# A change to a kernel

A Trainium2 kernel in raw Bass for eight cores. Each change is traced through the code before it is run; then its result is given, and at the end why.

## The inputs

From the reference program:

~~~python
D_MODEL = 1024
BATCH = 16
SEQ = 256
DEPTH = 1
DEC_BATCH = 2
DEC_SEQ = 1024
PAST_LEN = 512
GRID_W = 64
GLA_HEADS = 4
GLA_DK = 64
GLA_DV = 128
GLA_QK = GLA_HEADS * GLA_DK
GLA_WIDTH = GLA_HEADS * GLA_DV
GLA_GATE_RANK = 16
GLA_GATE_TEMP = 16.0
GLA_CHUNK = 64
DIFF_HEADS = 4
DIFF_DH = 64
DIFF_DV = 2 * DIFF_DH
DIFF_QK = DIFF_HEADS * 2 * DIFF_DH
DIFF_WIDTH = DIFF_HEADS * DIFF_DV
MIX_WIDTH = GLA_WIDTH + DIFF_WIDTH
ROPE_PAIRS = DIFF_DH // 4
ROPE_BASE = 10000.0
Q_BLOCK = 128
EPS = 1e-6
PROJ_SIZES = (GLA_QK, GLA_QK, GLA_WIDTH, GLA_GATE_RANK, GLA_GATE_RANK, DIFF_QK, DIFF_QK, DIFF_WIDTH, MIX_WIDTH)
PROJ_WIDTH = 3616
def setup_inputs(seed: int = 0) -> dict:
    key = jax.random.key(seed)
    ks = jax.random.split(key, 19)
    def nrm(k, shape, s):
        return s * jax.random.normal(k, shape, jnp.float32)
    return {
        'x_prompt': nrm(ks[0], (BATCH, SEQ, D_MODEL), 1.0),
        'x_sample': nrm(ks[1], (DEC_BATCH, DEC_SEQ, D_MODEL), 1.0),
        'cache_diff_k': nrm(ks[2], (DEC_BATCH, DEPTH, PAST_LEN, DIFF_HEADS, 2, DIFF_DH), 1.0),
        'cache_diff_v': nrm(ks[3], (DEC_BATCH, DEPTH, PAST_LEN, DIFF_HEADS, DIFF_DV), 1.0),
        'state_gla_fwd': nrm(ks[4], (DEC_BATCH, DEPTH, GLA_HEADS, GLA_DK, GLA_DV), 1.0),
        'state_gla_bwd': nrm(ks[5], (DEC_BATCH, DEPTH, GLA_HEADS, GLA_DK, GLA_DV), 1.0),
        'c': nrm(ks[6], (DEC_BATCH, D_MODEL), 1.0),
        'c_ctx': nrm(ks[7], (D_MODEL,), 1.0),
        'norm_gain': 1.0 + nrm(ks[8], (DEPTH, D_MODEL), 0.02),
        'w_mod': nrm(ks[9], (DEPTH, D_MODEL, 3 * D_MODEL), D_MODEL ** -0.5),
        'b_mod': nrm(ks[10], (DEPTH, 3 * D_MODEL), 0.02),
        'w_in': nrm(ks[11], (DEPTH, D_MODEL, PROJ_WIDTH), D_MODEL ** -0.5),
        'w_gla_alpha': nrm(ks[12], (DEPTH, 2, GLA_GATE_RANK, GLA_QK), GLA_GATE_RANK ** -0.5),
        'b_gla_alpha': 1.0 + nrm(ks[13], (DEPTH, 2, GLA_QK), 0.5),
        'diff_lambda': nrm(ks[14], (DEPTH, 4, DIFF_DH), 0.1),
        'gla_head_gain': 1.0 + nrm(ks[15], (DEPTH, GLA_DV), 0.02),
        'diff_head_gain': 1.0 + nrm(ks[16], (DEPTH, DIFF_DV), 0.02),
        'w_out': nrm(ks[17], (DEPTH, MIX_WIDTH, D_MODEL), MIX_WIDTH ** -0.5),
        'final_gain': 1.0 + nrm(ks[18], (D_MODEL,), 0.02),
    }
~~~

## The kernel

This version passes the check below. Parts that the changes do not touch are left out, as marked.

~~~python
import math
from contextlib import ExitStack
import numpy as np
import concourse.bass as bass
import concourse.mybir as mybir
from concourse.bass_utils import run_bass_kernel_spmd
F32 = mybir.dt.float32
BF16 = mybir.dt.bfloat16
AF = mybir.ActivationFunctionType
ALU = mybir.AluOpType
AX = mybir.AxisListType
N_CORES = 8
D = 1024
EPS = 1e-6
NTOK = 1536
NTILE = 12
PROJ = 3616
LAM_INIT = 0.2
SCALE_GLA = 0.125
SCALE_ATT = 0.125
C_LF01, C_LB01, C_LF16, C_LB16, C_MSF16, C_MSB16, C_ID, C_R, C_ONES, C_ONES16 = [i * 128 for i in range(10)]
C_TM = 10 * 128
NCONST = 10 * 128 + 4
M_DIR, M_DIR16, M_LR, M_SAME = 0, 6, 12, 16
NMASK = 16 + 3 * 128
SAME = {(0, 1): 0, (0, 2): 1, (1, 2): 2}
ARENA_BYTES = 207 * 1024
class Region:
    def __init__(self, arena, base, end):
        self.arena, self.base, self.cur, self.end = arena, base, base, end
    def take(self, shape, dt):
        per = 4 if dt == F32 else 2
        for s in shape[1:]:
            per *= s
        start = self.cur
        self.cur = start + (per + 31) // 32 * 32
        if self.cur > self.end:
            raise RuntimeError("region too small by %d" % (self.cur - self.end))
        v = self.arena[:, start:start + per].bitcast(dt)
        if len(shape) > 2:
            names = " ".join("d%d" % n for n in range(1, len(shape)))
            v = v.rearrange("p (%s) -> p %s" % (names, names), **{"d%d" % n: shape[n] for n in range(1, len(shape) - 1)})
        return v[0:shape[0]] if shape[0] < 128 else v
class Eng:
    def __init__(self, e, own):
        self.e, self.own, self.n, self.passed = e, own, 0, {}
    def wait_ge(self, sem, value):
        if value > self.passed.get(sem.name, 0):
            self.e.wait_ge(sem, value)
            self.passed[sem.name] = value
    def step(self, ins):
        ins.then_inc(self.own, 1)
        self.n += 1
        return self.n
def spread(main, side, lead=0):
    o, done = [], 0
    for n, it in enumerate(main):
        o += it
        if n >= lead:
            want = len(side) * (n - lead + 1) // (len(main) - lead)
            for s in side[done:want]:
                o += s
            done = want
    return o
def attention_steps():
    jobs = [(ci, h, p) for ci in range(3) for h in range(4) for p in range(1 if ci < 2 else 6)]
    steps = [[("qk",) + jobs[0], ("qk",) + jobs[1]]]
    for n, job in enumerate(jobs):
        st = [("qk",) + jobs[n + 2]] if n + 2 < len(jobs) else []
        st.append(("av",) + job)
        if job[2] == (0 if job[0] < 2 else 5):
            st.append(("ap",) + job[:2])
        steps.append(st)
    return steps
def work_order():
# ... lines 76 to 78 left out
    main = [("gq", 0, 0), ("gq", 1, 0)] + [("ab", T) for T in range(4)] + [("gq", 0, 1), ("gq", 1, 1)]
# ... lines 80 to 82 left out
    for n, it in enumerate(main):
        if it[0] == "ab":
            if it[1] < 6:
                late.setdefault(n + 2, []).append(("tr", it[1]))
            if it[1] % 2:
                late.setdefault(n + 2, []).append(("lr", it[1] // 2))
        if it == ("gv", 1):
            late.setdefault(n, []).append(("sq", 2))
        if it == ("gv", 3):
            late.setdefault(n, []).extend([("st", 2), ("rs", 2), ("xn", 2)])
        if it == ("gv", 5):
            late.setdefault(n, []).append(("h", 2))
        o += [it] + late.get(n, [])
    main, pend = [], []
    for h in range(4):
        main.append([("dq", h), ("rx", "q", h, 1)] + pend)
        pend = [("rr", "q", h, 1)]
    for h in range(4):
        main.append([("dk", h), ] + pend + [("rx", "k", h, 0), ("rx", "k", h, 1)])
        pend = []
        main.append([("dp", h), ("rr", "k", h, 0), ("rr", "k", h, 1)] + ([("tk", h - 1)] if h else []))
    main.append([("tk", 3)])
    side = [[("gz", u)] for u in (6, 7, 8, 0, 1)] + [[("gw", 8)], [("gz", 2)], [("gw", 7)], [("gz", 3)], [("gw", 6)], [("od",)],
            [("gz", 4)], [("gw", 0)], [("gz", 5)], [("gw", 1)], [("gw", 2)], [("gw", 3)], [("gw", 4)], [("gw", 5)]]
    o += spread(main, side)
    main = [[("G", 0, T)] for T in range(6)] + [[("dv", T)] for T in (8, 0, 9, 1, 10, 2, 11, 3, 4, 5, 6, 7)]
    main += [[("G", 1, T)] for T in range(6)]
    def post(T, half):
        return [[("hs", T, half)], [("hs", T + 1, half)], [("hp", T, half)], [("hp", T + 1, half)], [("ot", T, half)], [("ot", T + 1, half)]]
    steps = attention_steps()
    side = [[it] for it in (("gc", 0), ("gd", 0), ("gc", 1), ("oA",), ("ga", 0), ("gA", 0), ("gc", 2), ("ga", 1), ("gc", 3), ("gd", 1), ("go", 0),
                            ("ga", 2), ("gA", 1), ("hs", 0, 0), ("gc", 4), ("hs", 1, 0), ("ga", 3), ("hp", 0, 0), ("gc", 5), ("gd", 2), ("hp", 1, 0),
                            ("go", 1), ("gA", 2), ("ot", 0, 0), ("ga", 4), ("hs", 2, 0))]
    side += [steps[0], [("ot", 1, 0)], [("hs", 3, 0)], [("ga", 5)], [("hp", 2, 0)], steps[1], [("hp", 3, 0)], [("go", 2)], steps[2],
             [("ot", 2, 0)], [("hs", 4, 0)], steps[3], [("ot", 3, 0)], [("hs", 5, 0)], steps[4], [("hp", 4, 0)], steps[5], [("hp", 5, 0)], steps[6],
             [("ot", 4, 0)], steps[7], [("ot", 5, 0)], steps[8]]
    o += spread(main, side, 1)
    o += [("mr", 4), ("mr", 5)] + [("gb", i, nb) for i in range(2) for nb in range(2)]
    ends = post(0, 1) + [[("op", 0)], [("op", 1)], [("fs", 0)], [("fs", 1)], [("fn", 0)], [("fn", 1)]]
    ends += post(2, 1) + [[("op", 2)], [("op", 3)], [("fs", 2)], [("fs", 3)], [("fn", 2)], [("fn", 3)]]
    rest = steps[9:]
    for h in range(3):
        n = 6 * h + 6
        rest[n] = rest[n] + [("hs", "s", h)]
        rest[n + 1] = rest[n + 1] + [("hp", "s", h)]
        rest[n + 3] = rest[n + 3] + [("ot", "s", h)]
    o += spread(rest, ends)
    o += [("op", 4), ("op", 5), ("hs", "s", 3), ("hp", "s", 3), ("ot", "s", 3)]
    o += [("oq", 4), ("oq", 5), ("fs", 4), ("fs", 5), ("fn", 4), ("fn", 5)]
    return o
def evacuator(it):
    k = it[0]
    if k in ("rs", "gz", "gw", "gc", "gd", "od", "gb", "ot", "qk", "dv"):
        return "A"
    if k in ("ab", "gv", "gq", "tr", "tk", "dp"):
        return "A" if it[1] % 2 else "D"
    return "D"
NBANKS = {"st": 1, "mr": 1, "md": 1, "gq": 1, "ab": 1, "tr": 1, "lr": 1, "gv": 1, "dq": 2, "rr": 1, "gb": 1, "dk": 2, "dp": 1, "tk": 1,
          "dv": 1, "G": 1, "gz": 1, "gw": 1, "gc": 1, "gd": 1, "od": 1, "gA": 2, "oA": 2, "ga": 2, "go": 2, "ot": 1, "qk": 2, "av": 2, "op": 2}
def build_program():
    nc = bass.Bass("TRN2", target_bir_lowering=False)
    def din(name, shape):
        return nc.dram_tensor(name, list(shape), F32, kind="ExternalInput").ap()
    def dout(name, shape):
        return nc.dram_tensor(name, list(shape), F32, kind="ExternalOutput").ap()
    xT_d = din("xT", [8, 128, NTOK])
    xtm_d = din("xtm", [768, D])
    cvT_d = din("cvT", [128, 8, 2])
    gainT_d = din("gainT", [128, 8])
    wmod_d = din("wmod", [D, 3 * D])
# ... lines 153 to 175 left out
    with es:
        sems = {}
        def sem(name):
            if name not in sems:
                sems[name] = es.enter_context(nc.semaphore(name))
            return sems[name]
        P, A, V, G_, S_ = [Eng(e, sem("own_" + n)) for n, e in
                           (("pe", nc.tensor), ("act", nc.scalar), ("dve", nc.vector), ("pool", nc.gpsimd), ("sp", nc.sync))]
        ORDER = work_order()
        WHERE = {it: n for n, it in enumerate(ORDER)}
        NTH = {}
        BANKS, BEFORE, EV = {}, {}, {}
# ... lines 188 to 204 left out
        def free_banks(it):
            sets = [(b,) for b in range(8)] if NBANKS[it[0]] == 1 else [(b, b + 1) for b in (0, 2, 4, 6)]
            age = {c: max(last_read(held[b]) if b in held else -1 for b in c) for c in sets}
            c = min(sets, key=lambda c_: age[c_])
            if age[c] >= WHERE[it]:
                raise RuntimeError("no bank for %s" % (it,))
            return list(c)
        for it in ORDER:
# ... lines 213 to 228 left out
        for it in ORDER:
# ... lines 230 to 242 left out
        MM = {it: (sem("mm_" + it[0]), NTH[it]) for it in ORDER if it[0] in NBANKS}
        psum = nc.alloc_psum_tensor("psb", [128, 8, 512], F32)
        banks = [psum[:, i, :] for i in range(8)]
        def psb(it, i=0):
            return banks[BANKS[it][i]]
        def psb2(it):
            return psum[:, BANKS[it][0]:BANKS[it][0] + 2, :]
        arena = nc.alloc_sbuf_tensor("arena", [128, ARENA_BYTES], mybir.dt.uint8)
# ... lines 251 to 269 left out
        rr = [z0.take([128, 4], F32) for _ in range(2)]
# ... lines 271 to 276 left out
        def zone(n):
            r = Region(arena, z0.cur, z0.cur + n)
            z0.cur += n
            if z0.cur > ARENA_BYTES:
                raise RuntimeError("arena too small by %d" % (z0.cur - ARENA_BYTES))
            return r
        def again(z, skip=0):
            return Region(arena, z.base + skip, z.end)
        z1 = zone(4 * 1536 + 4 * 3072 + 12 * 1056)
        dqT = [z1.take([128, 768], BF16) for _ in range(4)]
        dkT = z1.take([128, 4, NTOK], BF16)
# ... lines 288 to 317 left out
        E = [t.take([128, 2, 512], BF16) for _ in range(4)]
# ... lines 319 to 329 left out
        lr_tm = [z6.take([128, 32], BF16) for _ in range(NTILE)]
        t = again(z6)
        attm = [t.take([128, 4, 256], BF16) for _ in range(3)]
        ktil = [t.take([128, 2, 2, 128], BF16) for _ in range(2)]
        sxb = [t.take([128, 4, 128], BF16) for _ in range(3)]
        t = again(z6)
        oT1 = t.take([128, 6, 4, 128], BF16)
        junk3 = t.take([128, D], F32)
        z7 = zone(26 * 1024)
        xu1 = z7.take([128, 8, 512], F32)
        t = again(z7)
        rcos = t.take([128, 1024], F32)
        rsin = t.take([128, 1024], F32)
        rx = [t.take([128, 512], BF16) for _ in range(4)]
        rt1 = [t.take([128, 512], F32) for _ in range(2)]
        rt2 = [t.take([128, 512], F32) for _ in range(2)]
        dkb = [t.take([128, 512], BF16) for _ in range(2)]
        ostage = [t.take([128, 512], F32) for _ in range(2)]
        t = again(z7)
        EB = [t.take([128, 2, 256], F32) for _ in range(2)]
        EBn = [t.take([128, 2, 256], F32) for _ in range(2)]
        qtil = [t.take([128, 2, 2, 128], BF16) for _ in range(6)]
        sx = [t.take([128, 4, 128], F32) for _ in range(3)]
        s_inb = t.take([128, 4, 128], BF16)
        t = again(z7)
        od = [t.take([128, 2, 4, 128], F32) for _ in range(2)] + [od2]
        fgain = t.take([128, D], F32)
        z8 = zone(26 * 1024)
        sqb = [z8.take([128, 8, 512], BF16) for _ in range(2)]
        t = again(z8)
        e_tm = [t.take([128, 512], F32) for _ in range(2)]
        ew = [t.take([128, 512], F32) for _ in range(2)]
        l_tm = [t.take([128, 512], BF16) for _ in range(9)]
        khat = [t.take([128, 512], BF16) for _ in range(9)]
        t = again(z8)
        s_in = t.take([128, 4, 128], F32)
        oT0 = [t.take([128, 4, 128], BF16) for _ in range(6)]
        t = again(z8, 14 * 1024)
        s0 = t.take([128, 4, 128], F32)
        t = again(z8, 8 * 1024)
        gt_bc = [t.take([128, D], F32) for _ in range(2)]
        mrow_g = t.take([2, D], F32)
        bmod_g = t.take([2, D], F32)
        xu = [xu0, xu1, xu0]
        OWN = [(0, 512), (512, 256)]
        SAMPLE = [(512, 512), (1024, 512)]
        xT_v = xT_d.rearrange("k p t -> p k t")
        WJOBS = [("win", 512), ("win", 1056), ("win", 1568), ("win", 2592), ("win", 2080), ("win", 3104), ("mod", 4), ("mod", 5)]
        WAT = {j: i for i, j in enumerate(WJOBS)}
        def wslot(job):
            i = WAT[job]
            return wbuf[i % 3], sem("d_w%d" % (i % 3)), 16 * (i // 3 + 1)
        def last(kind, *start):
            return [it for it in ORDER if it[:1 + len(start)] == (kind,) + start][-1]
        WLAST = [last("gv"), last("dq"), last("dp"), last("G", 0), last("dv"), last("G", 1), last("mr"), last("mr")]
        WLAST[2] = max(last("dp"), last("dk"), key=lambda it: WHERE[it])
        JOBS = [it for it in ORDER if it[0] == "qk"]
        RX = [it for it in ORDER if it[0] == "rx"]
        POSTS = [it[1:] for it in ORDER if it[0] == "hs"]
        OPS = [it for it in ORDER if it[0] == "op" and it[1] < 4 or it[0] == "oq"]
        ONO = {it[1]: i + 1 for i, it in enumerate(OPS)}
        PNO = {p: i for i, p in enumerate(POSTS)}
        STORES = [it for it in ORDER if it[0] in ("dp", "dv") and it[1] < 4]
        SNO = {it: i for i, it in enumerate(STORES)}
        FIRST, FIRST_MID, SECOND, SECOND_MID = range(4)
        def gla_buffers_free(e):
            e.wait_ge(sem("ropeadd"), 12)
            e.wait_ge(*MM[last("rr")])
            e.wait_ge(*MM[last("tk")])
        def first_weights_done(e):
            e.wait_ge(*MM[last("ab")])
            e.wait_ge(*MM[last("tr")])
            e.wait_ge(*MM[last("lr")])
        def sums_done(e):
            for k_ in ("gw", "gc", "gd", "od", "oA", "gA"):
                e.wait_ge(*MM[last(k_)])
        def kblock(ci, h, kb):
            if ci < 2:
                T = 2 * ci + kb
            elif kb < 4:
                return ckT[h][:, kb * 128:(kb + 1) * 128], cv1[kb][:, h, 0:129]
            else:
                T = kb
            return dkT[:, h, T * 128:(T + 1) * 128], dv1[T][:, h, 0:129]
        def pe():
            def mm(out, lhsT, rhs, start, stop):
                return nc.tensor.matmul(out, lhsT=lhsT, rhs=rhs, start=start, stop=stop)
            def h_ready(blk):
                P.wait_ge(sem("hA"), 3 * (blk + 1))
                P.wait_ge(sem("hD"), 5 * (blk + 1))
            def fm(it, wb, c0, ranges):
                for kc in range(8):
                    for ri, (t0, nt) in enumerate(ranges):
                        h_ready((t0 + nt - 1) // 512)
                        ins = mm(psb(it, ri)[:, 0:nt], wb[:, kc, c0:c0 + 128], hT[t0 // 512][:, kc, t0 % 512:t0 % 512 + nt],
                                 kc == 0, kc == 7)
                ins.then_inc(MM[it][0], 1)
            def tm(it, wb, c0, n, T):
                h_ready(T // 4)
                for kc in range(8):
                    ins = mm(psb(it)[:, 0:n], hT[T // 4][:, kc, (T % 4) * 128:(T % 4 + 1) * 128], wb[:, kc, c0:c0 + n],
                             kc == 0, kc == 7)
                ins.then_inc(MM[it][0], 1)
            ident = constb[:, C_ID:C_ID + 128]
            for it in ORDER:
# ... lines 435 to 453 left out
                elif k == "md":
# ... lines 455 to 461 left out
                    ins.then_inc(MM[it][0], 1)
                elif k == "gq":
                    P.wait_ge(sem("d_wAB"), 32)
                    fm(it, wAB, it[1] * 128, OWN[it[2]:it[2] + 1])
                elif k == "ab":
                    P.wait_ge(sem("d_wAB"), 32)
                    tm(it, wAB, 256, 288, it[1])
                elif k == "tr":
                    P.wait_ge(*EV[("ab", it[1])])
                    for j in range(2):
                        ins = mm(psb(it)[:, j * 128:(j + 1) * 128], gkb[it[1] % 3][:, j * 128:(j + 1) * 128], ident, True, True)
                    ins.then_inc(MM[it][0], 1)
                elif k == "lr":
                    q = it[1]
                    for i in range(2):
                        P.wait_ge(*EV[("ab", 2 * q + i)])
                        ins = mm(psb(it)[0:32, i * 128:(i + 1) * 128], lr_tm[2 * q + i], ident, True, True)
                    ins.then_inc(MM[it][0], 1)
                elif k in ("gv", "dp", "dv", "G"):
                    c0 = {"gv": 512, "dp": 1568, "dv": 2080}.get(k) or 2592 + it[1] * 512
                    wb, s, v = wslot(("win", c0))
                    P.wait_ge(s, v)
                    tm(it, wb, 0, 512, it[-1])
                elif k in ("dq", "dk"):
                    wb, s, v = wslot(("win", 1056 if k == "dq" else 1568))
                    P.wait_ge(s, v)
                    fm(it, wb, it[1] * 128, OWN if k == "dq" else SAMPLE)
                elif k == "rr":
                    _, kind, h, ri = it
                    n = NTH[("rx",) + it[1:]]
                    nt = 256 if kind == "q" else 512
                    P.wait_ge(sem("rxA"), n)
                    mm(psb(it)[:, 0:nt], constb[:, C_R:C_R + 128], rx[(n - 1) % 4][:, 0:nt], True, True).then_inc(MM[it][0], 1)
                elif k == "gb":
                    _, i, nb = it
                    P.wait_ge(sem("selr"), 1)
                    P.wait_ge(*EV[("mr", 5)])
                    mm(psb(it), selr[:, i, :], mrow_g[0:2, nb * 512:(nb + 1) * 512], True, True).then_inc(MM[it][0], 1)
                elif k == "tk":
                    P.wait_ge(*EV[("dp", it[1])])
                    for h in range(4):
                        ins = mm(psb(it)[:, h * 128:(h + 1) * 128], dkb[it[1] % 2][:, h * 128:(h + 1) * 128], ident, True, True)
                    ins.then_inc(MM[it][0], 1)
                elif k == "gz":
                    u = it[1]
                    P.wait_ge(sem("d_wal"), 32)
                    if u < 6:
                        P.wait_ge(*EV[("lr", u // 2)])
                        P.wait_ge(sem("lrT"), 1)
                        ins = mm(psb(it), lrT[:, u * 128:(u + 1) * 128], wal, True, True)
                    else:
                        P.wait_ge(*EV[("lr", u - 3)])
                        P.wait_ge(sem("lrTo"), 3)
                        for i in range(2):
                            t0 = (u - 6) * 256 + i * 128
                            ins = mm(psb(it)[:, i * 256:(i + 1) * 256], lrTo[:, t0:t0 + 128], walo, True, True)
                    ins.then_inc(MM[it][0], 1)
                elif k == "gw":
# ... lines 520 to 536 left out
                elif k == "gc":
                    T = it[1]
# ... lines 539 to 566 left out
                elif k == "gA":
                    p_ = it[1]
                    for i in range(2):
                        P.wait_ge(sem("khat"), NTH[("gw", 2 * p_ + i)])
                        P.wait_ge(*EV[("gv", 2 * p_ + i)])
                    for second in range(2 if p_ < 2 else 1):
                        for d in range(2):
                            T = 2 * p_ + (d ^ second)
# ... lines 575 to 579 left out
                elif k == "oA":
                    for T in range(6, NTILE):
                        P.wait_ge(*EV[("gv", T)])
                    for g_ in range(3):
                        P.wait_ge(sem("khat"), NTH[("gw", 6 + g_)])
# ... lines 585 to 591 left out
                elif k == "ga":
                    T = it[1]
# ... lines 594 to 601 left out
                elif k == "go":
                    p_ = it[1]
                    P.wait_ge(sem("sxb"), p_ + 1)
                    for i in range(2):
                        T = 2 * p_ + i
                        P.wait_ge(*EV[("ga", T)])
                        for j in range(2):
                            for hp in range(2):
                                h = 2 * j + hp
                                ob = psb(it, hp)[:, (i * 2 + j) * 128:(i * 2 + j + 1) * 128]
                                for d in range(2):
                                    mm(ob, attm[T % 3][:, hp * 2 + j, d * 128:(d + 1) * 128], gv_tm[T][:, h * 128:(h + 1) * 128], d == 0, False)
                                ds = [d for d in range(2) if p_ == 2 or d != i]
                                for d in ds:
                                    sb_ = sxb[p_] if d != i else s_inb
                                    ins = mm(ob, qtil[T][hp * 64:(hp + 1) * 64, d, j, :], sb_[hp * 64:(hp + 1) * 64, d * 2 + j, :], False, d == ds[-1])
                    ins.then_inc(MM[it][0], 1)
                elif k == "ot":
                    n = PNO[it[1:]]
                    P.wait_ge(sem("ogb"), n + 1)
                    for h in range(2 if it[1] == "s" else 4):
                        ins = mm(psb(it)[:, h * 128:(h + 1) * 128], ogb[n % 2][:, h * 128:(h + 1) * 128], ident, True, True)
                    ins.then_inc(MM[it][0], 1)
                elif k == "qk":
                    _, ci, h, p = it
                    if ci < 2:
                        P.wait_ge(*EV[("tk", 2 * ci)])
                        P.wait_ge(*EV[("tk", 2 * ci + 1)])
                        P.wait_ge(sem("dqp"), 4)
                    else:
                        P.wait_ge(sem("ropeadd"), 12)
                        P.wait_ge(sem("d_ck"), 64)
                    for i in range(2):
                        kap, _ = kblock(ci, h, 2 * p + i)
                        for m in range(2):
                            ins = mm(psb(it, m)[:, i * 256:(i + 1) * 256], kap[m * 64:(m + 1) * 64, :],
                                     dqT[h][m * 64:(m + 1) * 64, ci * 256:ci * 256 + 256], True, True)
                    ins.then_inc(MM[it][0], 1)
                elif k == "av":
                    _, ci, h, p = it
                    nkb = 2 if ci < 2 else 12
                    job = ("qk",) + it[1:]
                    P.wait_ge(*EV[job])
                    P.wait_ge(sem("dv1s"), NTILE)
                    if ci == 2:
                        P.wait_ge(sem("d_cv"), 64)
                        P.wait_ge(sem("cvs"), 4)
                    es_ = E[(NTH[job] - 1) % 4]
                    for i in range(2):
                        kb = 2 * p + i
                        _, vap = kblock(ci, h, kb)
                        if ci < 2 or kb >= 4:
                            P.wait_ge(*EV[("dv", 2 * ci + kb if ci < 2 else kb)])
                        for qb in range(2):
                            for m in range(2):
# ... lines 657 to 659 left out
                elif k == "op":
                    T = it[1]
# ... lines 662 to 673 left out
                elif k == "oq":
                    T = it[1]
                    P.wait_ge(*EV[("ot", "s", 3)])
                    for nb in range(2):
                        mm(psb(("op", T), nb), oT1[:, T, 3, :], woutb[:, 7, nb * 512:(nb + 1) * 512], False, True).then_inc(sem("op_done"), 1)
        def act():
            a = nc.scalar
            A.wait_ge(sem("d_small"), 64)
            a.activation(out=cs, in_=cvT, func=AF.Silu).then_inc(sem("cs"), 1)
            for it in ORDER:
# ... lines 684 to 687 left out
                if k == "sq":
                    b = it[1]
                    if b >= 2:
                        A.wait_ge(*MM[("st", b - 2)])
                    for hf in range(2):
                        A.wait_ge(sem("d_x%d%d" % (b, hf)), 16)
                        a.activation(out=sqb[b % 2][:, hf * 4:(hf + 1) * 4, :], in_=xu[b][:, hf * 4:(hf + 1) * 4, :],
                                     func=AF.Square).then_inc(sem("sq"), 1)
                elif k == "rs":
                    b = it[1]
                    A.wait_ge(*MM[("st", b)])
                    A.wait_ge(sem("epsb"), 1)
                    a.activation(out=rs1[b % 2], in_=psb(("st", b)), func=AF.Ln, bias=epsb, scale=1.0 / D).then_inc(EV[it][0], 1)
                    A.wait_ge(*EV[it])
                    if b >= 2:
                        A.wait_ge(sem("xn"), 2 * (b - 1))
                    a.activation(out=rstd[b % 2], in_=rs1[b % 2], func=AF.Exp, scale=-0.5).then_inc(sem("rstd"), 1)
                elif k == "h":
# ... lines 706 to 709 left out
                    for kc in (0, 3, 6):
                        a.activation(out=hT[b][:, kc, :], in_=xu[b][:, kc, :], func=AF.Identity, bias=modT[:, 0, kc, ii:ii + 1],
                                     scale=aT[:, kc, ii:ii + 1]).then_inc(sem("hA"), 1)
                    if b == 2:
                        A.wait_ge(sem("lam2"), 2)
# ... lines 715 to 719 left out
                elif k == "ab" and mine:
                    T = it[1]
# ... lines 722 to 724 left out
                    if T < 6:
                        if T >= 3:
                            A.wait_ge(*MM[("tr", T - 3)])
                        ins = a.copy(out=gkb[T % 3], in_=ps[:, 0:256])
                    ins.then_inc(EV[it][0], 1)
                elif k == "tr" and mine:
                    T = it[1]
                    a.copy(out=gkT[:, :, T * 128:(T + 1) * 128], in_=psb(it)[:, 0:256].rearrange("p (j t) -> p j t", j=2)).then_inc(EV[it][0], 1)
                elif k == "gv" and mine:
                    a.copy(out=gv_tm[it[1]], in_=psb(it)).then_inc(EV[it][0], 1)
                elif k == "rx":
                    _, kind, h, ri = it
# ... lines 737 to 739 left out
                    A.wait_ge(*MM[src])
                    A.wait_ge(sem("hD"), 10)
                    if n > 4:
                        A.wait_ge(*MM[("rr",) + RX[n - 5][1:]])
                    a.copy(out=rx[(n - 1) % 4][:, 0:nt], in_=psb(src, ri)[:, 0:nt]).then_inc(sem("rxA"), 1)
                elif k == "gb":
                    _, i, nb = it
                    sums_done(A)
                    a.copy(out=gt_bc[i][:, nb * 512:(nb + 1) * 512], in_=psb(it)).then_inc(EV[it][0], 1)
                elif k in ("dp", "dv") and mine:
                    T = it[1]
                    ps = psb(it)
                    if k == "dp":
                        if T >= 2:
                            A.wait_ge(*MM[("tk", T - 2)])
                        ins = a.copy(out=dkb[T % 2], in_=ps)
                    else:
                        ins = a.copy(out=dv1[T][:, :, 0:128], in_=ps.rearrange("p (h v) -> p h v", h=4))
                    if T < 4:
                        n = SNO[it]
                        if n >= 2:
                            A.wait_ge(sem("d_os%d" % (n % 2)), 16 * (n // 2))
                        ins = a.copy(out=ostage[n % 2], in_=ps)
                    ins.then_inc(EV[it][0], 1)
                elif k == "tk" and mine:
                    T = it[1]
                    A.wait_ge(sem("hD"), 15)
                    a.copy(out=dkT[:, :, T * 128:(T + 1) * 128], in_=psb(it).rearrange("p (h t) -> p h t", h=4)).then_inc(EV[it][0], 1)
                elif k == "G":
                    _, nb, T = it
                    A.wait_ge(*MM[it])
                    a.activation(out=Gt[:, T, nb * 512:(nb + 1) * 512], in_=psb(it), func=AF.Tanh, scale=0.5).then_inc(sem("tanh"), 1)
                elif k == "gz":
                    u = it[1]
                    n = NTH[it]
                    if n > 2:
                        A.wait_ge(sem("l"), n - 2)
                    a.activation(out=e_tm[n % 2], in_=psb(it), func=AF.Exp, scale=-1.0).then_inc(EV[it][0], 1)
                    A.wait_ge(*EV[it])
                    a.activation(out=l_tm[u], in_=e_tm[n % 2], func=AF.Ln, bias=1.0, scale=1.0).then_inc(sem("l"), 1)
# ... lines 780 to 815 left out
                elif k == "ot":
                    _, T, half = it
                    pv = psb(it).rearrange("p (h t) -> p h t", h=4)
                    if T == "s":
                        a.copy(out=oT1[:, 4:6, half, :], in_=pv[:, 0:2, :]).then_inc(EV[it][0], 1)
                    elif half == 0:
                        A.wait_ge(sem("khat"), 9)
                        a.copy(out=oT0[T], in_=pv).then_inc(EV[it][0], 1)
                    else:
                        A.wait_ge(*MM[("go", 2)])
                        a.copy(out=oT1[:, T], in_=pv).then_inc(EV[it][0], 1)
                elif k == "qk":
                    n = NTH[it] - 1
# ... lines 829 to 833 left out
                elif k == "fs":
                    T = it[1]
# ... lines 836 to 842 left out
        def dve():
            v = nc.vector
            v.memset(epsb, EPS).then_inc(sem("epsb"), 1)
            for it in ORDER:
# ... lines 847 to 863 left out
                elif k == "mt":
                    V.wait_ge(*MM[("md", 3)])
                    V.wait_ge(sem("d_small"), 64)
                    v.tensor_tensor(out=modT.rearrange("p a b c -> p (a b) c"), in0=psb(("md", 0))[:, 0:32].rearrange("p (a c) -> p a c", c=2),
# ... lines 868 to 873 left out
                elif k == "h":
# ... lines 875 to 877 left out
                    for kc in (1, 2, 4, 5, 7):
                        v.tensor_scalar(out=hT[b][:, kc, :], in0=xu[b][:, kc, :], scalar1=aT[:, kc, ii:ii + 1], scalar2=modT[:, 0, kc, ii:ii + 1],
                                        op0=ALU.mult, op1=ALU.add).then_inc(sem("hD"), 1)
                    if b == 1:
                        v.memset(lrT, 1.0).then_inc(sem("lrT"), 1)
# ... lines 883 to 915 left out
                elif k == "ab" and mine:
                    T = it[1]
# ... lines 918 to 920 left out
                    if T < 6:
                        if T >= 3:
                            V.wait_ge(*MM[("tr", T - 3)])
                        ins = v.tensor_copy(out=gkb[T % 3], in_=ps[:, 0:256])
                    ins.then_inc(EV[it][0], 1)
                elif k == "tr" and mine:
                    T = it[1]
# ... lines 928 to 940 left out
                elif k == "dq":
                    h = it[1]
                    V.wait_ge(*MM[it])
                    V.wait_ge(sem("hA"), 9)
                    v.tensor_copy(out=dqT[h][:, 0:512], in_=psb(it, 0)).then_inc(sem("dqp"), 1)
                elif k == "rx":
# ... lines 947 to 952 left out
                    if n > 2:
                        V.wait_ge(sem("ropeadd"), n - 2)
                    v.tensor_tensor(out=rt1[(n - 1) % 2][:, 0:nt], in0=psb(("d" + kind, h), ri)[:, 0:nt], in1=rcos[:, c0:c0 + nt],
                                    op=ALU.mult).then_inc(EV[it][0], 1)
                elif k == "rr":
                    _, kind, h, ri = it
                    n = NTH[("rx",) + it[1:]]
                    nt = 256 if kind == "q" else 512
                    c0 = 512 * ri if kind == "k" else 0
                    if n > 2:
                        V.wait_ge(sem("ropeadd"), n - 2)
                    v.tensor_tensor(out=rt2[(n - 1) % 2][:, 0:nt], in0=psb(it)[:, 0:nt], in1=rsin[:, c0:c0 + nt], op=ALU.mult).then_inc(EV[it][0], 1)
                elif k == "dp" and mine:
                    T = it[1]
                    ps = psb(it)
                    if T >= 2:
                        V.wait_ge(*MM[("tk", T - 2)])
                    v.tensor_copy(out=dkb[T % 2], in_=ps)
                    n = SNO[it]
                    if n >= 2:
                        V.wait_ge(sem("d_os%d" % (n % 2)), 16 * (n // 2))
                    v.tensor_copy(out=ostage[n % 2], in_=ps).then_inc(EV[it][0], 1)
                elif k == "tk" and mine:
                    T = it[1]
                    V.wait_ge(sem("hA"), 9)
                    v.tensor_copy(out=dkT[:, :, T * 128:(T + 1) * 128], in_=psb(it).rearrange("p (h t) -> p h t", h=4)).then_inc(EV[it][0], 1)
                elif k == "G":
                    _, nb, T = it
                    V.wait_ge(sem("tanh"), NTH[it])
                    g_ = Gt[:, T, nb * 512:(nb + 1) * 512]
                    v.scalar_tensor_tensor(out=g_, in0=g_, scalar=1.0, in1=psb(it), op0=ALU.add, op1=ALU.mult).then_inc(EV[it][0], 1)
                elif k == "gw":
                    u = it[1]
                    V.wait_ge(*EV[it])
                    kv = gk_tm[:, u:u + 1, :].to_broadcast([128, 2, 256]) if u < 6 else gk_tm[:, 2 * u - 6:2 * u - 4, :]
                    for T in ((u,) if u < 6 else (2 * u - 6, 2 * u - 5)):
                        V.wait_ge(*EV[("ab", T)])
                    n = NTH[it]
                    v.tensor_tensor(out=khat[u].rearrange("p (a b) -> p a b", a=2), in0=kv,
                                    in1=ew[n % 2].rearrange("p (a b) -> p a b", a=2), op=ALU.mult).then_inc(sem("khat"), 1)
                elif k == "gc":
                    T = it[1]
                    V.wait_ge(*EV[it])
                    for j in range(2):
                        for ri in range(2):
                            V.wait_ge(*EV[("gq", j, ri)])
                    v.tensor_tensor(out=qtil[T], in0=gqT[:, :, T * 128:(T + 1) * 128].unsqueeze(1).to_broadcast([128, 2, 2, 128]),
                                    in1=EB[NTH[it] % 2].rearrange("p d (j t) -> p d j t", j=2), op=ALU.mult).then_inc(sem("qt"), 1)
                elif k == "ga":
                    T = it[1]
# ... lines 1003 to 1029 left out
                    def by(kind):
                        return dd[p_][:, kind, :].unsqueeze(2).to_broadcast([128, 4, 128])
# ... lines 1032 to 1079 left out
                        V.wait_ge(sem("G"), 12)
# ... lines 1081 to 1083 left out
                        V.wait_ge(sem("G"), NTH[("G", half, T)])
# ... lines 1085 to 1104 left out
                elif k == "oq" or k == "op" and it[1] < 4:
                    T = it[1]
                    n = ONO[T]
                    ii = 0 if T < 4 else 1
                    V.wait_ge(*MM[last("G")])
                    if n > 2:
                        V.wait_ge(sem("d_y%d" % (T % 2)), 16 * ((n - 1) // 2))
                    V.wait_ge(*EV[("gb", 1, 1)])
                    for nb in range(2):
                        V.wait_ge(sem("op_done"), 2 * (n - 1) + nb + 1)
# ... lines 1115 to 1120 left out
                elif k == "fn":
                    T = it[1]
# ... lines 1123 to 1125 left out
        def pool():
            p = nc.gpsimd
            def load_weights(i):
                job = WJOBS[i]
                buf, s, _ = wslot(job)
                if i >= 3:
                    G_.wait_ge(*MM[WLAST[i - 3]])
                c0 = job[1] if job[0] == "win" else job[1] * 512
                src = win_d if job[0] == "win" else wmod_d
                p.dma_start(out=buf, in_=src[:, c0:c0 + 512].rearrange("(k p) n -> p k n", p=128)).then_inc(s, 16)
            p.dma_start(out=constb, in_=const_d).then_inc(sem("d_const"), 16)
            p.dma_start(out=maskb, in_=mask_d).then_inc(sem("d_const"), 16)
# ... lines 1138 to 1148 left out
            for it in ORDER:
                k = it[0]
                if k == "rr":
# ... lines 1152 to 1156 left out
                    G_.wait_ge(*EV[("rx",) + it[1:]])
                    G_.wait_ge(sem("hA"), 9)
                    dst = dqT[h][:, 512:768] if kind == "q" else dkT[:, h, 512 + c0:1024 + c0]
                    p.tensor_tensor(out=dst, in0=rt1[(n - 1) % 2][:, 0:nt], in1=rt2[(n - 1) % 2][:, 0:nt], op=ALU.add).then_inc(sem("ropeadd"), 1)
                elif k == "gc":
                    T = it[1]
# ... lines 1163 to 1168 left out
                    if n > 2:
                        G_.wait_ge(*MM[("ga", T - 2)])
                    G_.wait_ge(*EV[("tr", 4)])
                    G_.wait_ge(*EV[("tr", 5)])
                    p.tensor_tensor(out=ktil[T % 2], in0=gkT[:, :, T * 128:(T + 1) * 128].unsqueeze(1).to_broadcast([128, 2, 2, 128]),
                                    in1=EBn[n % 2].rearrange("p d (j t) -> p d j t", j=2), op=ALU.mult).then_inc(sem("kt"), 1)
# ... lines 1175 to 1179 left out
                    p.tensor_tensor(out=g_, in0=g_, in1=hg[:, nb:nb + 1, :].to_broadcast([128, 4, 128]), op=ALU.mult).then_inc(sem("G"), 1)
# ... lines 1181 to 1190 left out
                elif k == "fs":
                    T = it[1]
# ... lines 1193 to 1213 left out
        def sp():
# ... lines 1215 to 1225 left out
            q.dma_start(out=dlam, in_=dlam_d.partition_broadcast(128)).then_inc(sem("d_dlam"), 16)
            S_.wait_ge(sem("hA"), 3)
            S_.wait_ge(sem("hD"), 5)
            for hf in range(2):
                q.dma_start(out=xu[2][:, hf * 4:(hf + 1) * 4, :], in_=xT_v[:, hf * 4:(hf + 1) * 4, 2 * 512:3 * 512]).then_inc(sem("d_x2%d" % hf), 16)
            S_.wait_ge(sem("hA"), 6)
            S_.wait_ge(sem("hD"), 10)
            q.dma_start(out=rcos, in_=cos_d).then_inc(sem("d_rope"), 16)
            q.dma_start(out=rsin, in_=sin_d).then_inc(sem("d_rope"), 16)
            for it in ORDER:
                k = it[0]
                if it in SNO:
                    T = it[1]
# ... lines 1239 to 1259 left out
                elif k == "op" and it[1] < 4:
                    T = it[1]
                    S_.wait_ge(sem("yadd"), ONO[T])
                    q.dma_start(out=xt[T % 2], in_=xtm_d[(T + 2) * 128:(T + 3) * 128, :]).then_inc(sem("d_xt%d" % (T % 2)), 16)
                elif k == "fn":
                    T = it[1]
# ... lines 1266 to 1279 left out
def _consts():
# ... lines 1281 to 1291 left out
    R = np.zeros((128, 128), np.float32)
# ... lines 1293 to 1318 left out
def make_in_maps(x_prompt, x_sample, cache_diff_k, cache_diff_v, state_gla_fwd, state_gla_bwd, c, c_ctx,
# ... lines 1320 to 1337 left out
    for j in range(N_CORES):
# ... lines 1339 to 1342 left out
        X = np.concatenate([x_prompt[2 * j], x_prompt[2 * j + 1], x_sample[b][tok]], axis=0)
# ... lines 1344 to 1355 left out
        m.update({
# ... lines 1357 to 1359 left out
            "ckT": f(np.transpose(f(cache_diff_k)[b, 0].reshape(512, 4, 128), (1, 2, 0))),
            "cv": f(f(cache_diff_v)[b, 0].reshape(512, 512)),
            "s0": f(np.stack([f(state_gla_fwd)[b, 0].reshape(2, 128, 128), f(state_gla_bwd)[b, 0].reshape(2, 128, 128)], axis=0).transpose(2, 0, 1, 3).reshape(128, 512)),
            "mask": mask, "ropecos": cos, "ropesin": sin,
        })
        maps.append(m)
    return maps
def assemble(results):
    y_prompt = np.zeros((16, 256, D), np.float32)
    y_sample = np.zeros((2, 1024, D), np.float32)
    ndk = np.zeros((16, 1, 256, 4, 2, 64), np.float32)
    ndv = np.zeros((16, 1, 256, 4, 128), np.float32)
    nsf = np.zeros((16, 1, 4, 64, 128), np.float32)
    nsb = np.zeros((16, 1, 4, 64, 128), np.float32)
    for j, res in enumerate(results):
        b, r = j // 4, j % 4
        y_prompt[2 * j:2 * j + 2] = np.asarray(res["yp"]).reshape(2, 256, D)
        y_sample[b, r * 256:(r + 1) * 256] = np.asarray(res["ys"])
        ndk[2 * j:2 * j + 2, 0] = np.asarray(res["ndk"]).reshape(2, 256, 4, 2, 64)
        ndv[2 * j:2 * j + 2, 0] = np.asarray(res["ndv"]).reshape(2, 256, 4, 128)
        ns = np.asarray(res["ns"]).reshape(2, 128, 2, 2, 128).transpose(2, 0, 3, 1, 4)
        nsf[2 * j:2 * j + 2, 0] = ns[0].reshape(2, 4, 64, 128)
        nsb[2 * j:2 * j + 2, 0] = ns[1].reshape(2, 4, 64, 128)
    return (y_prompt, y_sample, ndk, ndv, nsf, nsb)
_NC_CACHE = {}
def kernel(**inputs):
    maps = make_in_maps(**inputs)
    if "nc" not in _NC_CACHE:
        _NC_CACHE["nc"] = build_program()
    nc = _NC_CACHE["nc"]
    res = run_bass_kernel_spmd(nc, maps, core_ids=list(range(N_CORES)))
    return assemble(res.results)
~~~

## The check

Each version is built for the chip and then run in the instruction-level simulator with its race detector on. The run must end, and the outputs must be finite and agree with the reference within bounds. A version can fail by a data race, a semaphore race, a deadlock, NaN or inf, wrong values, a read of memory that it has not written, or a refusal by the build. The simulator fills memory that was never written with NaN and refuses most reads of bytes that still belong to an earlier tile.

## Change 1, to the kernel above

~~~diff
--- before.py
+++ after.py
@@ -100,8 +100,7 @@
     for h in range(4):
         main.append([("dk", h), ] + pend + [("rx", "k", h, 0), ("rx", "k", h, 1)])
         pend = []
-        main.append([("dp", h), ("rr", "k", h, 0), ("rr", "k", h, 1)] + ([("tk", h - 1)] if h else []))
-    main.append([("tk", 3)])
+        main.append([("dp", h), ("rr", "k", h, 0), ("rr", "k", h, 1)])
     side = [[("gz", u)] for u in (6, 7, 8, 0, 1)] + [[("gw", 8)], [("gz", 2)], [("gw", 7)], [("gz", 3)], [("gw", 6)], [("od",)],
             [("gz", 4)], [("gw", 0)], [("gz", 5)], [("gw", 1)], [("gw", 2)], [("gw", 3)], [("gw", 4)], [("gw", 5)]]
     o += spread(main, side)
@@ -134,10 +133,10 @@
     k = it[0]
     if k in ("rs", "gz", "gw", "gc", "gd", "od", "gb", "ot", "qk", "dv"):
         return "A"
-    if k in ("ab", "gv", "gq", "tr", "tk", "dp"):
+    if k in ("ab", "gv", "gq", "tr", "dp"):
         return "A" if it[1] % 2 else "D"
     return "D"
-NBANKS = {"st": 1, "mr": 1, "md": 1, "gq": 1, "ab": 1, "tr": 1, "lr": 1, "gv": 1, "dq": 2, "rr": 1, "gb": 1, "dk": 2, "dp": 1, "tk": 1,
+NBANKS = {"st": 1, "mr": 1, "md": 1, "gq": 1, "ab": 1, "tr": 1, "lr": 1, "gv": 1, "dq": 2, "rr": 1, "gb": 1, "dk": 2, "dp": 1,
           "dv": 1, "G": 1, "gz": 1, "gw": 1, "gc": 1, "gd": 1, "od": 1, "gA": 2, "oA": 2, "ga": 2, "go": 2, "ot": 1, "qk": 2, "av": 2, "op": 2}
 def build_program():
     nc = bass.Bass("TRN2", target_bir_lowering=False)
@@ -343,7 +342,6 @@
         rx = [t.take([128, 512], BF16) for _ in range(4)]
         rt1 = [t.take([128, 512], F32) for _ in range(2)]
         rt2 = [t.take([128, 512], F32) for _ in range(2)]
-        dkb = [t.take([128, 512], BF16) for _ in range(2)]
         ostage = [t.take([128, 512], F32) for _ in range(2)]
         t = again(z7)
         EB = [t.take([128, 2, 256], F32) for _ in range(2)]
@@ -373,6 +371,7 @@
         xu = [xu0, xu1, xu0]
         OWN = [(0, 512), (512, 256)]
         SAMPLE = [(512, 512), (1024, 512)]
+        PROMPTS = [(0, 512)]
         xT_v = xT_d.rearrange("k p t -> p k t")
         WJOBS = [("win", 512), ("win", 1056), ("win", 1568), ("win", 2592), ("win", 2080), ("win", 3104), ("mod", 4), ("mod", 5)]
         WAT = {j: i for i, j in enumerate(WJOBS)}
@@ -395,7 +394,6 @@
         def gla_buffers_free(e):
             e.wait_ge(sem("ropeadd"), 12)
             e.wait_ge(*MM[last("rr")])
-            e.wait_ge(*MM[last("tk")])
         def first_weights_done(e):
             e.wait_ge(*MM[last("ab")])
             e.wait_ge(*MM[last("tr")])
@@ -477,15 +475,15 @@
                         P.wait_ge(*EV[("ab", 2 * q + i)])
                         ins = mm(psb(it)[0:32, i * 128:(i + 1) * 128], lr_tm[2 * q + i], ident, True, True)
                     ins.then_inc(MM[it][0], 1)
-                elif k in ("gv", "dp", "dv", "G"):
-                    c0 = {"gv": 512, "dp": 1568, "dv": 2080}.get(k) or 2592 + it[1] * 512
+                elif k in ("gv", "dv", "G"):
+                    c0 = {"gv": 512, "dv": 2080}.get(k) or 2592 + it[1] * 512
                     wb, s, v = wslot(("win", c0))
                     P.wait_ge(s, v)
                     tm(it, wb, 0, 512, it[-1])
-                elif k in ("dq", "dk"):
+                elif k in ("dq", "dk", "dp"):
                     wb, s, v = wslot(("win", 1056 if k == "dq" else 1568))
                     P.wait_ge(s, v)
-                    fm(it, wb, it[1] * 128, OWN if k == "dq" else SAMPLE)
+                    fm(it, wb, it[1] * 128, {"dq": OWN, "dk": SAMPLE, "dp": PROMPTS}[k])
                 elif k == "rr":
                     _, kind, h, ri = it
                     n = NTH[("rx",) + it[1:]]
@@ -497,11 +495,6 @@
                     P.wait_ge(sem("selr"), 1)
                     P.wait_ge(*EV[("mr", 5)])
                     mm(psb(it), selr[:, i, :], mrow_g[0:2, nb * 512:(nb + 1) * 512], True, True).then_inc(MM[it][0], 1)
-                elif k == "tk":
-                    P.wait_ge(*EV[("dp", it[1])])
-                    for h in range(4):
-                        ins = mm(psb(it)[:, h * 128:(h + 1) * 128], dkb[it[1] % 2][:, h * 128:(h + 1) * 128], ident, True, True)
-                    ins.then_inc(MM[it][0], 1)
                 elif k == "gz":
                     u = it[1]
                     P.wait_ge(sem("d_wal"), 32)
@@ -625,8 +618,7 @@
                 elif k == "qk":
                     _, ci, h, p = it
                     if ci < 2:
-                        P.wait_ge(*EV[("tk", 2 * ci)])
-                        P.wait_ge(*EV[("tk", 2 * ci + 1)])
+                        P.wait_ge(*EV[("dp", h)])
                         P.wait_ge(sem("dqp"), 4)
                     else:
                         P.wait_ge(sem("ropeadd"), 12)
@@ -750,9 +742,8 @@
                     T = it[1]
                     ps = psb(it)
                     if k == "dp":
-                        if T >= 2:
-                            A.wait_ge(*MM[("tk", T - 2)])
-                        ins = a.copy(out=dkb[T % 2], in_=ps)
+                        A.wait_ge(sem("hD"), 15)
+                        ins = a.copy(out=dkT[:, T, 0:512], in_=ps)
                     else:
                         ins = a.copy(out=dv1[T][:, :, 0:128], in_=ps.rearrange("p (h v) -> p h v", h=4))
                     if T < 4:
@@ -761,10 +752,6 @@
                             A.wait_ge(sem("d_os%d" % (n % 2)), 16 * (n // 2))
                         ins = a.copy(out=ostage[n % 2], in_=ps)
                     ins.then_inc(EV[it][0], 1)
-                elif k == "tk" and mine:
-                    T = it[1]
-                    A.wait_ge(sem("hD"), 15)
-                    a.copy(out=dkT[:, :, T * 128:(T + 1) * 128], in_=psb(it).rearrange("p (h t) -> p h t", h=4)).then_inc(EV[it][0], 1)
                 elif k == "G":
                     _, nb, T = it
                     A.wait_ge(*MM[it])
@@ -965,17 +952,12 @@
                 elif k == "dp" and mine:
                     T = it[1]
                     ps = psb(it)
-                    if T >= 2:
-                        V.wait_ge(*MM[("tk", T - 2)])
-                    v.tensor_copy(out=dkb[T % 2], in_=ps)
+                    V.wait_ge(sem("hA"), 9)
+                    v.tensor_copy(out=dkT[:, T, 0:512], in_=ps)
                     n = SNO[it]
                     if n >= 2:
                         V.wait_ge(sem("d_os%d" % (n % 2)), 16 * (n // 2))
                     v.tensor_copy(out=ostage[n % 2], in_=ps).then_inc(EV[it][0], 1)
-                elif k == "tk" and mine:
-                    T = it[1]
-                    V.wait_ge(sem("hA"), 9)
-                    v.tensor_copy(out=dkT[:, :, T * 128:(T + 1) * 128], in_=psb(it).rearrange("p (h t) -> p h t", h=4)).then_inc(EV[it][0], 1)
                 elif k == "G":
                     _, nb, T = it
                     V.wait_ge(sem("tanh"), NTH[it])
@@ -1375,7 +1357,7 @@
         b, r = j // 4, j % 4
         y_prompt[2 * j:2 * j + 2] = np.asarray(res["yp"]).reshape(2, 256, D)
         y_sample[b, r * 256:(r + 1) * 256] = np.asarray(res["ys"])
-        ndk[2 * j:2 * j + 2, 0] = np.asarray(res["ndk"]).reshape(2, 256, 4, 2, 64)
+        ndk[2 * j:2 * j + 2, 0] = np.asarray(res["ndk"]).reshape(4, 128, 512).transpose(2, 0, 1).reshape(2, 256, 4, 2, 64)
         ndv[2 * j:2 * j + 2, 0] = np.asarray(res["ndv"]).reshape(2, 256, 4, 128)
         ns = np.asarray(res["ns"]).reshape(2, 128, 2, 2, 128).transpose(2, 0, 3, 1, 4)
         nsf[2 * j:2 * j + 2, 0] = ns[0].reshape(2, 4, 64, 128)
~~~

### Trace

1. The hunks in order.
 - `work_order`: the four `("tk", T)` items go; `("dp", h)` keeps its place with its two `rr`.
 - `evacuator`, `NBANKS`: `tk` goes. `dp` keeps one bank and its A/D parity.
 - z7 second layout: `dkb` goes, so `ostage` moves down.
 - `PROMPTS = [(0, 512)]` is new.
 - `gla_buffers_free`: the wait on `MM[last("tk")]` goes.
 - PE: `dp` moves from `tm` to `fm`; the `tk` block goes; prompt `qk` waits `EV[("dp", h)]`.
 - ACT and DVE: `dp` writes `dkT[:, T, 0:512]` in place of `dkb`, keeps the `ostage` copy; the `tk` blocks go.
 - `assemble`: `ndk` is read as [4, 128, 512] and transposed.

2. `work_order`. Trip h=0 gives `dk 0, rr q 3 1, rx k 0 0, rx k 0 1`, then `dp 0, rr k 0 0, rr k 0 1`; h=3 ends with `dp 3` and its `rr`. Nothing printed still names `tk`. Lines 76-78 and 80-82 are left out and could add items, but no printed line suggests one. Bank choice is computed from `ORDER`, so a shorter list re-plans itself.

3. PE `dp`. `fm(it, wb, h*128, [(0,512)])`: kc 0..7, one range, `h_ready(511 // 512 = 0)`, stationary `wb[:, kc, h*128:h*128+128]`, moving `hT[0][:, kc, 0:512]`. Output is [128, 512] fp32, exactly one 2 KiB bank, matching `NBANKS["dp"] = 1`. Weight slot 1568 is still released by `WLAST[2] = max(last("dp"), last("dk"))`. Legal.

4. Values of `dkT`. Before, `tk` transposed token-major K per head, giving partition = feature within head and free = token. Now PSUM holds features h*128..h*128+127 on partitions and tokens 0..511 on the free axis. `kblock` reads `dkT[:, h, T*128:(T+1)*128]` for T 0..3, which is inside 0:512. No rope touched the prompt keys in the old path either. Same values, with the bf16 rounding from fp32 PSUM as before.

5. Does `dkT` get written early over old bytes, or collide with rope? The old waits `hD >= 15` (ACT) and `hA >= 9` (DVE) travel to the new write. Pool's sum goes to columns 512 and up, so it is disjoint. This is settled by `dst = ... dkT[:, h, 512 + c0:1024 + c0]`.

6. Does prompt `qk` see `dkT`? It waits `EV[("dp", h)]`, and that increment sits on the second instruction (the `ostage` copy) of the same engine. The Trainium skill (the PSUM page) says ScalarE and VectorE queues are strict FIFO; the increment fires on completion of the second copy, which follows the first in that queue. The earlier `dp` likewise put one increment after two copies. For job (0, h) only `dp h` is needed, since it holds all 512 tokens.

7. `ndk`. Store n=0..3 writes `ostage[n % 2]`, [128 features, 512 tokens]. If SP stores row block T*128 (lines 1239 on are left out), `ndk` is [4, 128, 512] with index (h, feature, token); `.transpose(2, 0, 1)` gives (token, h, feature), and the reshape to (2, 256, 4, 2, 64) is right. The host hunk fits.

8. z7 addresses, in bytes from the base.
 - Rope layout: `rcos` 0-4096, `rsin` 4096-8192, `rx` 4 x 1024 to 12288, `rt1` 2 x 2048 to 16384, `rt2` to 20480. Old: `dkb` 2 x 1024 = 20480-22528, `ostage` 22528-26624. New: `ostage[0]` 20480-22528, `ostage[1]` 22528-24576.
 - GLA layout: `EB` 2 x 2048 to 4096, `EBn` to 8192, `qtil` 6 x 1024 to 14336, `sx` 3 x 2048 to 20480, `s_inb` 4 x 128 x 2 = 1024: 20480-21504.
 So `s_inb` formerly lay over `dkb[0]` and now lies over the first half of `ostage[0]`. `ostage` formerly overlapped no GLA tile.

9. Are the lifetimes of `ostage[0]` and `s_inb` apart? `STORES` are `dp 0..3` (n=0..3) and then `dv 0..3` (n=4..7). `ostage[0]` takes n = 0, 2, 4, 6, that is `dp 0`, `dp 2`, `dv 0`, `dv 2`; ACT evacuates every `dv`. `s_inb` is read by PE in `go`: `sb_ = sxb[p_] if d != i else s_inb` with `ds` holding d == i only for p_ == 2, so by `go 2`.

10. Place both in `ORDER`. The last `main` has 6 `G 0`, 12 `dv`, 6 `G 1` = 24 items; `side` has 26 + 23 = 49. With lead 1, `want = 49*n // 23`. `dv 0` is main n=7 and `dv 2` n=11. `go 2` is side index 33, so it needs want 34, at n=16 (49*16//23 = 34). Hence `dv 0` and `dv 2` are issued before `go 2`, in the phase in which the GLA tiles are live. `oA`, which gives the other-chunk states, is side index 3 and comes out at n=2, well before `dv 0`.

11. The writer of `s_inb` is in a left-out part, so its position cannot be quoted. Both placements can be tested.
 - Written before ACT's `dv 0` copy: that copy or `dv 2`'s puts fp32 tokens over `s_inb` before `go 2` reads it, and ACT's only reuse wait is `A.wait_ge(sem("d_os%d" % (n % 2)), 16 * (n // 2))`, which concerns the store DMAs. Also `dp 2`'s store DMA may still be reading `ostage[0]` (its completion is awaited in print only by ACT at n=4, `d_os0 >= 32`), and `gla_buffers_free` waits only `ropeadd` and `rr`.
 - Written after `dv 2`'s copy: the store DMA of n=6 still reads 20480-22528, and no printed line makes a writer of `s_inb` wait `d_os0 >= 64`; n=6 is the last user of `ostage[0]`.
 A write between `dv 0` and `dv 2` meets both troubles.

12. Could other chains order them? PE's `go 2` waits `sxb` and `EV[("ga", T)]`; ACT's `dv` waits for its own matmul and `d_os`. The store is a DMA, and the Trainium skill (the DMA page) says the full count is the evidence that the data landed. The old code needed no such wait, because `ostage` shared no bytes with GLA tiles, so hidden lines had no cause to carry one.

13. The removed `tk` wait in `gla_buffers_free` guarded `dkb`, which is gone; in itself it is no loss. What is missing is any guard for `ostage[0]`. In the rope layout, `EB`, `EBn`, `qtil` and `sx` overlap only rope tiles, still covered by `ropeadd >= 12` and the last `rr`. `od` and `fgain` end at 16384 at most, clear of it.

14. Weighing: the arithmetic, layout and waits of the new K path hold. The fault is the moved `ostage[0]` lying over `s_inb`: an unordered write against a DMA read or an ACT write. Overwritten state would also give wrong values, but the detector meets the unordered pair first. A data race is the forecast.

Verdict before the run: it fails with a data race (chance of passing: 5 in 100).

### Result

The version failed with a data race.

~~~text
RaceCondition: Single-core race (core 0)
WRITE(arena) without proper synchronization with prior op READ(arena) that updates d_os0 to 64, but this WRITE only waited on d_os0 >= 32. The prior op is SDMA packets on HWDGE queue of SP (qSPDynamicHW) engines 0,1,2,3,4,5,6,7,8,9,10,11,12,13,14,15 (#23 on engine 0).
Prior Instruction I-3275 :  SP DMACopy out=[dt.float32@ndv_set+131072:[[512, 128], [1, 512]]] in=[dt.float32@arena_set+44656:[[52992, 128], [1, 512]]] queue=qSPDynamicHW mode=Copy oob_is_err=True cce_op=AluOpType.bypass single_packet=False ant_dge_precooked=True  update:S[d_os0]+=16
Current Instruction I-2743 : DVE TensorTensor out=[dt.bfloat16@arena_set+89312:[[105984, 128], [1, 512]]] in=[dt.float32@arena_set+46192:[[52992, 128], [1, 512]], dt.float32@arena_set+2012:[[52992, 128], [1, 4], [0, 128]]] op=AluOpType.mult 
~~~

## Trying a fix

Steps 8 and 11 found it: float32 offset 44656 and bfloat16 offset 89312 are both byte 178624, `ostage[0]` and `s_inb`. I-3275 is the `dv 2` store, `d_os0` 64; I-2743 writes `s_inb` knowing only 32. Restoring the old `ostage` address separates them without new waits.

~~~diff
--- before.py
+++ after.py
@@ -343,4 +343,5 @@
         rt1 = [t.take([128, 512], F32) for _ in range(2)]
         rt2 = [t.take([128, 512], F32) for _ in range(2)]
+        t = again(z7, 22 * 1024)
         ostage = [t.take([128, 512], F32) for _ in range(2)]
         t = again(z7)
~~~

`ostage` again occupies 22528 to 26624 of z7, exactly its end, while `s_inb` ends at 21504, so neither the store nor ACT's copies touch it. The other tiles keep their addresses and no wait changes. What remains is a fault the race hid: likely in the left-out store lines, bank plan or `ndk` row order. The key path traced sound, so passing is likely. Chance of passing: 91 in 100.

The patched version passed the check.

The run confirms that the changed key path and the restored `ostage` offset pass together; the patched version was not run on a chip. The patch cures the fault: the two tiles share no bytes, and no wait was added. It gives up the 2048 bytes that removing `dkb` freed, which stay empty in the rope layout. No other printed place needs mending.

## Why change 1 failed

The rule that decides the case is that a compute instruction may overwrite the source of a DMA only once its engine is ordered after the DMA's completion, and that a count smaller than the DMA's full one does not show that the reading is over. It comes from the message and from the Trainium skill (the DMA page).

Before the change no such wait was needed. `ostage` lay clear of every GLA tile, and `s_inb` lay over `dkb[0]`, whose last reader `gla_buffers_free` awaited.

A chip could be harmed: the DMA may store overwritten bytes in `ndv`, or the `dv 2` copy may overwrite `s_inb` before `go 2` reads it. Not run.

The trace in hindsight. The forecast was right, by the right cause. Step 8 decided it by setting the two layouts side by side in bytes; steps 9 to 11 gave the lifetimes. The counts of 24 main and 49 side items, and 34 at n=16 for `go 2`, recompute.

Step 11 rested on a left-out line, the writer of `s_inb`, and tested both placements. The result names the pair of the second, the `dv 2` store and the write of `s_inb`. It does not show that the write is ordered after ACT's `dv 2` copy: ACT waits `d_os0 >= 48` before that copy, and the write knew only 32. Step 12's "hidden lines had no cause to carry one" was inference; the message bears it out for this write.

The other fault named, `dv` copies landing on `s_inb` before `go 2`, is absent from the patched version, since the tiles no longer overlap.

To carry over. When a buffer is removed from a bump-allocated region that is laid out again for a later phase, recompute the byte offsets of every buffer taken after it and check for each new overlap that a wait, or a chain of waits, orders the two uses, including the completion count of any DMA that reads or writes the moved buffer.
